# A change to a kernel

A Trainium2 kernel in raw Bass. Each change is traced through the code before it is run; then its result is given, and at the end why.

## The inputs

From the reference program:

~~~python
D_MODEL = 1024
BATCH = 1
SEQ = 512
DEPTH = 2
DEC_BATCH = 8
DEC_SEQ = 8
PAST_LEN = 2048
PAGE_SIZE = 128
N_MIXERS = 2
N_MLA_LAYERS = (DEPTH + N_MIXERS - 1) // N_MIXERS
N_SSM_LAYERS = DEPTH // N_MIXERS
N_HEADS = 16
D_NOPE = 64
D_ROPE = 32
D_V = 64
Q_LORA = 512
KV_LORA = 256
ROPE_THETA = 10000.0
Q_BLOCK = 128
D_IN_MLA = Q_LORA + KV_LORA + D_ROPE
GROUP_SIZE = 16
N_GROUPS = D_MODEL // GROUP_SIZE
STATE_DIM = 64
DT_MIN = 1e-3
DT_MAX = 1e-1
D_FF = 4 * D_MODEL
EPS = 1e-6
kernel_name = "hybrid_mla_s5_decoder_step"
~~~

The reference program's inputs, by name, type and shape:

~~~text
x_prompt: float32 [1, 512, 1024]
x_sample: float32 [8, 8, 1024]
cache_ckv: float32 [1, 160, 128, 256]
cache_kpe: float32 [1, 160, 128, 32]
state_ssm_re: float32 [1, 8, 64, 64]
state_ssm_im: float32 [1, 8, 64, 64]
page_table: int32 [8, 16]
norm_mix: float32 [2, 1024]
norm_mlp: float32 [2, 1024]
norm_final: float32 [1024]
mla_w_in: float32 [1, 1024, 800]
mla_q_norm: float32 [1, 512]
mla_kv_norm: float32 [1, 256]
mla_w_q_up: float32 [1, 512, 1536]
mla_w_kv_up: float32 [1, 256, 2048]
mla_w_o: float32 [1, 1024, 1024]
ssm_a_re: float32 [1, 64, 64]
ssm_a_im: float32 [1, 64, 64]
ssm_log_dt: float32 [1, 64]
ssm_b_re: float32 [1, 64, 64, 16]
ssm_b_im: float32 [1, 64, 64, 16]
ssm_c_re: float32 [1, 64, 16, 64]
ssm_c_im: float32 [1, 64, 16, 64]
ssm_d: float32 [1, 1024]
ssm_w_glu: float32 [1, 1024, 2048]
mlp_w1: float32 [2, 1024, 4096]
mlp_w2: float32 [2, 4096, 1024]
~~~

## The kernel

This version passes the check below. Parts that the changes do not touch are left out, as marked.

~~~python
from contextlib import ExitStack
import math
import concourse.bass as bass
from concourse import mybir
from concourse.alu_op_type import AluOpType as ALU
F32 = mybir.dt.float32
F32R = mybir.dt.float32r
BF16 = mybir.dt.bfloat16
I32 = mybir.dt.int32
ACT = mybir.ActivationFunctionType
AX = mybir.AxisListType
ds = bass.ds
P = 128
D = 1024
KT = D // P
SEQ, DEC_B, DEC_Q = 512, 8, 8
# ... lines 17 to 19 left out
HEADS, NOPE, ROPE, DV = 16, 64, 32, 64
QL_D, KV_D = 512, 256
# ... lines 22 to 25 left out
PAGES, PAGE = 16, 128
PAST = PAGES * PAGE
# ... lines 28 to 46 left out
CREDIT = 1
class Tally:
# ... lines 49 to 55 left out
    def now(self, back=0):
# ... lines 57 to 65 left out
def build(nc, I, O):
    ctx = ExitStack()
    with ctx:
        def sb(name, shape, dt=F32):
            return ctx.enter_context(nc.sbuf_tensor(name, shape, dt))
        def sem(name):
            return ctx.enter_context(nc.semaphore(name))
# ... lines 73 to 98 left out
        stat = sb("stat", [P, 36])
# ... lines 100 to 111 left out
        CN = flat_c.rearrange("p (b n) -> p b n", b=DEC_B)
# ... lines 113 to 125 left out
        SW = PAST + DEC_Q
# ... lines 127 to 135 left out
        kpT3 = cut_view(3 * 256).rearrange("p (a n) -> p a n", a=3)
        S = view(2 * SW).rearrange("p (a n) -> p a n", a=2)
        PT = view(PAST).rearrange("p (g n) -> p g n", g=PAGES)
        OLn = sq[:, 0, 0:256]
        PTN = sq[:, 0, 256:256 + P]
        pages = side[:, 0:8192].rearrange("p (a g n) -> p a g n", a=2, g=PAGES)
# ... lines 142 to 182 left out
        bank23 = ctx.enter_context(nc.psum_tensor("bank23", [P, 2, 512], F32))
        bank45 = ctx.enter_context(nc.psum_tensor("bank45", [P, 2, 512], F32))
        bank67 = ctx.enter_context(nc.psum_tensor("bank67", [P, 2, 512], F32))
        bank6, bank7 = bank67[:, 0, :], bank67[:, 1, :]
# ... lines 187 to 238 left out
        quarter_used = sem("quarter_used")
        qb_ready, qp_ready = sem("qb_ready"), sem("qp_ready")
        ct_done, ct_hi, ct_sb, kt_a, kt_v = sem("ct_done"), sem("ct_hi"), sem("ct_sb"), sem("kt_a"), sem("kt_v")
        sc_done, sc_sb, dm_ready, d_exp = sem("sc_done"), sem("sc_sb"), sem("dm_ready"), sem("d_exp")
        dt_done, dt_a, dt_v, ov_done, ol_sb, olt_done, olt_sb = (
            sem("dt_done"), sem("dt_a"), sem("dt_v"), sem("ov_done"), sem("ol_sb"), sem("olt_done"), sem("olt_sb"))
# ... lines 245 to 272 left out
        R_A, R_B, R_MLP, R_GLU, R_END = 0, 8, [16, 32], 24, 40
# ... lines 274 to 320 left out
        def _(sp):
# ... lines 322 to 353 left out
            c0 = QL_D + KV_D
            sp.dma_start(wraw[:, 2, :, 64:96], w_in[:, :, c0:c0 + 32]).then_inc(w_loaded[2], 16)
            sp.dma_start(wraw[:, 2, :, 96:112], w_in[:, :, c0 + 16:c0 + 32]).then_inc(w_loaded[2], 16)
            sp.dma_start(wraw[:, 2, :, 112:128], w_in[:, :, c0:c0 + 16]).then_inc(w_loaded[2], 16)
            def pair_weights(p):
                for h in range(2):
                    sp.dma_start(wq[:, :, h, 0:HD], w_qup[:, :, ds(p * (2 * HD) + h * HD, HD)]).then_inc(hw_in, 16)
# ... lines 361 to 365 left out
            def chunk_out(c):
# ... lines 367 to 375 left out
                sp.dma_start(BSTD[:, :, ds(c * QC, QC), :], bstc[:, :, :, :]).then_inc(bs_out, 16)
# ... lines 377 to 400 left out
            def load_pages(i, par):
                at = [physical(sp, i, par, g) for g in range(PAGES)]
                for c in range(4):
                    if not isinstance(i, int):
                        sp.wait_ge(quarter_used, i * 8 + (4 * par + c - 7))
# ... lines 406 to 417 left out
            sp.wait_ge(quarter_used, 4 * (DEC_B - 1))
            sp.dma_start(wkvf[:, :, :], w_kvup).then_inc(wkvf_in, 16)
            sp.wait_ge(kp3_sb, DEC_B)
# ... lines 421 to 454 left out
            with sp.Fori(1, 4) as it:
                for s in range(4):
                    load_block(it * 4 + (B_GLU + s), w_glu[:, :, ds(it * (2 * P) + (s // 2) * P + (1 - s % 2) * D, P)],
# ... lines 458 to 468 left out
        def _(pool):
# ... lines 470 to 494 left out
            with pool.Fori(0, PAIRS) as p:
# ... lines 496 to 499 left out
                def chunk_product(n, out, b_re, b_im):
                    shape = [P, QC, n, GS]
                    pw = lambda a: PW[:, 9 * a:9 * a + n, ds(p * QC, QC)].rearrange("p k q -> p q k")\
# ... lines 503 to 510 left out
                t = chunk_product(T, Y, bb[:, 0, ds(p * QC, QC), :], bb[:, 1, ds(p * QC, QC), :])
# ... lines 512 to 519 left out
                t = chunk_product(9, CA, Cp[:, 0, ds(p * QC, QC), :], Cp[:, 1, ds(p * QC, QC), :])
# ... lines 521 to 528 left out
                for j in range(4):
                    g = p * 4 + j
                    pool.dma_start(KP0[:, ds(g, 1), :].rearrange("p o n -> p (o n)"),
                                   I["cache_kpe"][0][ds(physical(pool, 0, 0, g), 1)].rearrange("o p n -> (o p) n"))\
                        .then_inc(keys0_in, 16)
            def load_keys(i, par):
                pool.wait_ge(kp3_sb, i * 2 + (par - 1))
                if not isinstance(i, int):
                    apart(pool)
                for g in range(PAGES):
                    pool.dma_start(KP[:, par, g, :],
                                   I["cache_kpe"][0][ds(physical(pool, i, par, g), 1)].rearrange("o p n -> (o p) n"))\
                        .then_inc(keys_in[par], 16)
            def rest_of_queries(b, par):
                pool.wait_ge(qh_ready, b + 1)
                if not isinstance(b, int):
                    apart(pool)
# ... lines 546 to 554 stand in the diff
                    rest_of_queries(i * 2 + par, par)
                    load_keys(i + 1, par)
            for par in range(2):
                rest_of_queries(DEC_B - 2 + par, par)
            pool.wait_ge(nat_sb, 5)
            pool.dma_start(O["sample_kpe"].rearrange("a b q n -> (a b q) n"), kpeNat[0:NS, BLK, :]).then_inc(out_sem, 16)
            pool.dma_start(O["prompt_kpe"][0, 0].rearrange("(t p) n -> p t n", p=P), kpeNat[:, 0:BLK, :])\
                .then_inc(out_sem, 16)
# ... lines 563 to 567 left out
            pool.dma_start(O["sample_ckv"][0].rearrange("b q n -> q b n"), CN[0:DEC_Q, :, :]).then_inc(out_sem, 16)
# ... lines 569 to 603 left out
        def _(pe):
            for s in (t_done, pv_done, sc_done, dt_done, ov_done, olt_done, uk_done, yt_done, kd_done):
                pe.sem_inc(s, CREDIT)
            def transpose(out, in_, rows=None):
                k = in_.shape[0]
                b = in_.base_partition()
                return pe.transpose(out, in_, ident[b:b + k, b:b + k])
            pe.wait_ge(head_in, 16 * 7)
            transpose(bank45[:, 1, 0:VROWS], vrow[0:VROWS, :]).then_inc(head_done, 1)
            pe.wait_ge(smp_in, 16)
            for k in range(KT):
                ins = transpose(bank45[:, 0, k * NS:(k + 1) * NS], xnat[0:NS, BLK, k * P:(k + 1) * P])
# ... lines 616 to 642 left out
            def turn_c(a):
                for t in range(8):
                    ins = transpose(bank45[0:ST, t // 4, (t % 4) * P:(t % 4 + 1) * P], Cn[:, a, t, :])
                ins.then_inc(c_done, 1)
            def tokens_to_rows(c0, done):
                for j in range(BLK):
                    pe.matmul(bank45[:, 0, j * P:(j + 1) * P], stat[:, c0 + j:c0 + j + 1].to_broadcast([P, P]), ident[:, :],
                              start=True, stop=True)
                pe.matmul(bank45[:, 1, 0:NS], stat[:, c0 + BLK:c0 + BLK + 1].to_broadcast([P, P]), ident[:, 0:NS],
                          start=True, stop=True).then_inc(done, 1)
            def turn_powers():
                pe.wait_ge(powers_ready, 1)
                for a in range(20):
                    ins = transpose(bank45[:, a // 16, (a % 16) * GP:(a % 16) * GP + GP], nat[0:GP, 3 + a, :])
                ins.then_inc(pw_done, 1)
            def sum_squares(n, q_end, src=acc):
                pe.wait_ge(sq_used, q_end)
                for a in range(2):
                    ins = pe.matmul(bank45[:, a, 0:HALF], ones[:, :], src[:, a * HALF:(a + 1) * HALF],
                                    start=True, stop=True)
                ins.then_inc(ss_done, 1)
            def block_mm(n, bank, tokens, first, last, s=None, new=None):
# ... lines 665 to 679 left out
                else:
                    for j, (k, wp, xp) in enumerate(steps):
                        if wp == HI and xp == HI:
                            pe.wait_ge(h_hi, new + k + 1)
                        if xp == LO:
                            pe.wait_ge(*low_part(new, k))
# ... lines 686 to 723 left out
            def unit_scores(p, u):
# ... lines 725 to 727 left out
                bank = score_banks[u % 3]
                pe.matmul(bank[:, 0:n], qT[0:HD, h, blk * P:(blk + 1) * P], kT[0:HD, h, 0:n],
                          start=True, stop=False)
                pe.matmul(bank[:, blk * P:n], ident16[:, :], cmask16[:, :], start=False, stop=True).then_inc(s_done, 1)
            def unit_turn(p, u):
                h, blk = UNITS[u]
                pe.wait_ge(p_sb, p * 8 + (u + 1 + CREDIT))
                for t in range(blk + 1):
                    ins = transpose(bank23[:, u % 2, t * P:(t + 1) * P], probs[u % 3][:, t * P:(t + 1) * P])
                ins.then_inc(t_done, 1)
            def pair_values(p, u):
                blk = UNITS[u][1]
                pe.wait_ge(pt_sb, p * 8 + (u + 2))
                for t in range(blk + 1):
                    for h in range(2):
                        ins = pe.matmul(bank45[64 * h:64 * h + 64, 0, blk * P:(blk + 1) * P],
# ... lines 744 to 746 left out
            def chunk_turn(p):
                pe.wait_ge(y_made, p * 2 + 2 + CREDIT)
                pe.wait_ge(ql_sb, p * 4 + 4 + CREDIT)
                for a, bank in enumerate((bank45[:, 1, :], bank7)):
                    for q in range(QC):
                        ins = transpose(bank[:, q * P:(q + 1) * P], Y[:, a, q, :])
                ins.then_inc(yt_done, 1)
            def chunk_lags(p):
# ... lines 755 to 757 left out
                for q in range(QC):
                    for a in range(2):
                        ins = pe.matmul(bank7[0:2 * GS, q * P:(q + 1) * P],
# ... lines 761 to 764 left out
            with pe.Fori(0, PAIRS) as p:
# ... lines 766 to 775 left out
                for r in range(2):
                    ins = pe.matmul(bank45[:, 0, :], wkv[:, r, 0, :, :].rearrange("p h n -> p (h n)"), ckvT[:, r, 0:SEQ],
# ... lines 778 to 780 left out
                for t in range(BLK):
                    for r in range(2):
                        ins = pe.matmul(bank45[:, 1, t * P:(t + 1) * P], ckvT[:, r, t * P:(t + 1) * P],
                                        wkv[:, r, 1, :, :].rearrange("p h n -> p (h n)"), start=(r == 0), stop=(r == 1))
                ins.then_inc(v_done, 1)
                for h in range(2):
                    for r in range(2):
                        ins = transpose(bank6[0:NOPE, (2 * h + r) * P:(2 * h + r + 1) * P], wkv[:, r, 0, h, :])
# ... lines 789 to 793 left out
                for h in range(2):
                    for r in range(2):
                        ins = pe.matmul(bank7[:, (2 * h + r) * NS:(2 * h + r + 1) * NS], ukT[0:NOPE, 2 * h + r, :],
# ... lines 797 to 816 left out
            def turn_pages(b, par, g):
                first = isinstance(b, int) and b == 0
                if g % 2 == 0 and not first:
                    pe.wait_ge(page_in[par][g // 2], b * 32 + 32 * par)
                if g == 0:
                    if first:
                        pe.wait_ge(page0_in, 16 * PAGES)
                    pe.wait_ge(kp3_sb, b + 1)
                if not (first and g < 2):
# ... lines 826 to 832 stand in the diff
                        ins = transpose(bank01[:, g % 2, r * 256 + j * P:r * 256 + (j + 1) * P],
                                        pages[:, par, 2 * g + j, r * P:(r + 1) * P])
                ins.then_inc(ct_done, 1)
            def group_scores(b, par, g):
                n = DEC_Q if g == 8 else 256
                bank = bank45[:, g % 2, 0:n]
                if g < 8:
                    pe.wait_ge(ct_sb, b * 8 + (g + 1))
                    pe.wait_ge([kt_a, kt_v][g % 2], b * 4 + (g // 2 + 1))
                pe.wait_ge(sc_sb, b * 9 + (g - 1 if g >= 2 else 0) + CREDIT)
                new = b * DEC_Q
                cols = slice(new, new + DEC_Q) if isinstance(b, int) else ds(new, DEC_Q)
                first = True
                for wp, parts in PASSES:
                    for xp in parts:
                        for r in range(2):
                            rhs = cT[g % 3][:, xp, r, :] if g < 8 else ckvN[:, xp, r, cols]
                            pe.matmul(bank, QLb[:, par, wp, r, :], rhs, start=first, stop=False)
                            first = False
                rhs = kpT3[0:3 * ROPE, g % 3, :] if g < 8 else kpeN3[0:3 * ROPE, cols]
                ins = pe.matmul(bank, QP3[0:3 * ROPE, par, :], rhs, start=False, stop=(g < 8))
# ... lines 854 to 904 stand in the diff
            pe.wait_ge(kpe_raw, 1)
            for j in range(BLK):
                if j >= 2:
                    pe.wait_ge(nat_sb, j - 1)
                for r in range(2):
                    transpose(pair[j % 2][:, 0, r * P:(r + 1) * P], ckvT[:, r, j * P:(j + 1) * P])
                transpose(pair[j % 2][:, 0, 256:256 + ROPE], kpR[64:96, j * P:(j + 1) * P]).then_inc(nat_done, 1)
            pe.wait_ge(kd_sb, PAIRS + CREDIT)
            pe.wait_ge(nat_sb, 4)
            transpose(pair[0][0:NS, 0, 0:ROPE], kpR[64:96, SEQ:N]).then_inc(nat_done, 1)
            for j in range(4):
                for b in (2 * j, 2 * j + 1):
                    for r in range(2):
                        dst = [bank45[:, 0, :], bank45[:, 1, :], bank6[:, :], bank7[:, :]][j]
                        ins = transpose(dst[0:DEC_Q, (b % 2) * 256 + r * P:(b % 2) * 256 + (r + 1) * P],
                                        ckvT[:, r, SEQ + b * DEC_Q:SEQ + (b + 1) * DEC_Q])
                ins.then_inc(nat_done, 1)
# ... lines 922 to 937 stand in the diff
                for r in range(2):
                    ins = pe.matmul(bank01[64 * (h % 2):64 * (h % 2) + 64, 0, (h // 2) * NS:(h // 2 + 1) * NS],
                                    wkvf[:, r, h * P + NOPE:(h + 1) * P],
                                    OLT[:, r, :, :].rearrange("p b (q h) -> p b q h", h=HEADS)[:, :, :, h],
                                    start=(r == 0), stop=(r == 1))
            ins.then_inc(os_done, 1)
            for m in range(8):
                pe.wait_ge(tile_free, T_B + m - 1)
                block_mm(B_B + m, pair[(T_B + m) % 2], from_o, True, True, new=R_B if m == 0 else None)
            def mlp(i):
                for half in range(2):
                    n0, t0, z0 = B_MLP[i] + 32 * half, T_MLP[i] + 24 * half, 32 * i + 16 * half
                    with pe.Fori(0, 4) as it:
                        for s in range(4):
                            pe.wait_ge(tile_free, it * 4 + (t0 + s - 1))
                            block_mm(it * 4 + (n0 + s), pair[(t0 + s) % 2], from_h, True, True, (n0 + s) % CUT,
                                     new=R_MLP[i] if half == 0 and s == 0 else None)
# ... lines 955 to 974 left out
            def tokens_down(t):
# ... lines 976 to 978 left out
                for j in range(BLK):
                    transpose(bank45[:, t % 2, j * P:(j + 1) * P], gained[:, t % 2, j * P:(j + 1) * P])
                transpose([bank6, bank7][t % 2][0:NS, 0:P], gained[:, t % 2, SEQ:N]).then_inc(fin_t, 1)
# ... lines 982 to 985 left out
            for a in range(2):
                for t in range(2):
                    ins = transpose(bank6[:, (2 * a + t) * P:(2 * a + t + 1) * P], h0n[:, 2 * a + t, :])
# ... lines 989 to 1025 left out
            def outputs_by_channel(k):
# ... lines 1027 to 1029 left out
                for t in range(T):
                    ins = transpose(bank45[:, t // 4, (t % 4) * NC:(t % 4 + 1) * NC], yblk[0:NC, k % 2, t, :])
# ... lines 1032 to 1035 left out
            for a in range(2):
                for t in range(2):
                    transpose(bank7[:, (2 * a + t) * P:(2 * a + t + 1) * P],
                              XG[:, a, 1 + 4 * t:5 + 4 * t, :].rearrange("p c q -> p (c q)"))
                ins = transpose(bank6[0:GP, a * P:(a + 1) * P], XG[:, a, 0, :])
# ... lines 1041 to 1046 left out
            with pe.Fori(0, 4) as it:
                for s in range(4):
# ... lines 1049 to 1052 left out
                    block_mm(it * 4 + (B_GLU + s), pair[(T_GLU + s) % 2], from_g, True, True, (B_GLU + s) % CUT,
                             new=R_GLU if s == 0 else None)
# ... lines 1055 to 1062 left out
        def _(act):
            for s in (sig_ready, o_sb, p_exp, sc_sb, dt_a, yt_sb):
                act.sem_inc(s, CREDIT)
            def copy(out, in_, scale=1.0):
                return act.activation(out, in_, ACT.Copy, scale=scale)
# ... lines 1068 to 1093 left out
            copy(vecs[:, :], bank45[:, 1, 0:VROWS]).then_inc(head_sb, 1)
            act.wait_ge(head_done, 2)
            copy(xT[:, :, SEQ:N], bank45[:, 0, :].rearrange("p (k n) -> p k n", k=KT)).then_inc(head_sb, 1)
            act.wait_ge(head_sb, 1)
            act.wait_ge(head_sb, 2)
            def square_tokens(t):
                rows = P if t < BLK else NS
                act.activation(xnat[0:rows, t, :], xnat[0:rows, t, :], ACT.Square,
                               accum_out=stat[0:rows, t:t + 1]).then_inc(ssx_ready, 1)
# ... lines 1103 to 1117 left out
            def cut_tokens(dst, ready, r0):
                for k in range(KT):
                    act.wait_ge(ready, r0 + k + 1 if r0 is not None else 1)
                    act.activation(dst[:, k, HI, :], hT[:, k, :], ACT.Copy).then_inc(h_hi, 1)
            for k in range(KT):
                act.wait_ge(tile_done, k + 1)
                copy(xT[:, k, 0:SEQ], bank67[:, k % 2, :]).then_inc(tile_free, 1)
# ... lines 1125 to 1132 left out
            for m in range(6):
# ... lines 1134 to 1143 left out
                if m < 2:
                    copy(halves(ckvT[:, m, :]), src).then_inc(tile_free, 1)
# ... lines 1146 to 1150 left out
                if m == 2:
                    act.wait_ge(r0_stat, 2)
                    act.activation(stat[:, BLK + 1:2 * BLK + 2], stat[:, BLK + 1:2 * BLK + 2], ACT.Sqrt).then_inc(r0_root, 1)
                    act.wait_ge(const_in, 16 * 4)
                    act.wait_ge(head_in, 16 * 7)
                    copy(ident16[:, :], ident[:, :]).then_inc(mask_cut, 1)
                    copy(cmask16[:, :], cmask[:, :]).then_inc(mask_cut, 1)
                if m == 5:
                    act.wait_ge(pw_done, 1)
                    copy(PW[:, 0:16, :].rearrange("p a q -> p (a q)"), bank45[:, 0, :])
                    copy(PW[:, 16:20, :].rearrange("p a q -> p (a q)"), bank45[:, 1, 0:4 * GP]).then_inc(pw_sb, 1)
# ... lines 1162 to 1164 left out
            def unit_exp(p, u):
                n = (UNITS[u][1] + 1) * P
                act.wait_ge(nm_ready, p * 8 + (u + 1))
                act.activation(score_banks[u % 3][:, 0:n], score_banks[u % 3][:, 0:n], ACT.Exp,
                               bias=stat[:, u % 3:u % 3 + 1],
                               accum_out=stat[:, 3 + u % 3:4 + u % 3]).then_inc(p_exp, 1)
            def unit_turned(p, u):
# ... lines 1172 to 1174 left out
                copy(probT[:, u % 2, 0:blk + 1, :].rearrange("p t n -> p (t n)"), bank23[:, u % 2, 0:(blk + 1) * P])\
                    .then_inc(pt_sb, 1)
            def heads_out(p):
                act.wait_ge(pv_done, p * 8 + 8 + CREDIT)
                copy(hT[:, ds(p, 1), 0:SEQ].rearrange("p o n -> p (o n)"), bank45[:, 0, :]).then_inc(o_sb, 2)
            def chunk_turned(p):
                act.wait_ge(yt_done, p + 1 + CREDIT)
                act.wait_ge(bs_out, p * 16 + CREDIT)
                for a, bank in enumerate((bank45[:, 1, :], bank7)):
                    ins = copy(bstc[:, a].rearrange("p q n -> p (q n)"), bank)
                ins.then_inc(yt_sb, 1)
                act.wait_ge(kd_done, p + CREDIT)
                for half in range(2):
                    rows = slice(64 * half, 64 * half + 64)
                    copy(bbD[rows, :, :, GS * half:GS * half + GS], bb[rows, :, ds(p * QC, QC), :]).then_inc(bbD_sb, 1)
            with act.Fori(0, PAIRS) as p:
                act.wait_ge(k_done, p + 1)
                copy(kT[0:NOPE, 0, :], bank45[0:NOPE, 0, :]).then_inc(k_sb, 1)
                copy(kT[0:NOPE, 1, :], bank45[NOPE:P, 0, :]).then_inc(k_sb, 1)
                act.wait_ge(uk_done, p + 1 + CREDIT)
                copy(ukT[0:NOPE, :, :].rearrange("p a n -> p (a n)"), bank6[0:NOPE, :]).then_inc(uk_sb, 1)
# ... lines 1196 to 1204 left out
            for j in range(BLK):
                act.wait_ge(nat_done, j + 1)
                copy(ckvNat[:, j // 2, j % 2, :], pair[j % 2][:, 0, 0:KV_D])
                copy(kpeNat[:, j, :], pair[j % 2][:, 0, KV_D:KV_D + ROPE]).then_inc(nat_sb, 1)
            act.wait_ge(nat_done, 5)
            copy(kpeNat[0:NS, BLK, :], pair[0][0:NS, 0, 0:ROPE]).then_inc(nat_sb, 1)
            for j, src in enumerate((bank45[:, 0, :], bank45[:, 1, :], bank6[:, :], bank7[:, :])):
                act.wait_ge(nat_done, 6 + j)
                copy(CN[0:DEC_Q, 2 * j:2 * j + 2, :].rearrange("p b n -> p (b n)"), src[0:DEC_Q]).then_inc(nat_sb, 1)
            def pages_turned(b, par, g):
                act.wait_ge(ct_done, b * 8 + (g + 1))
                if not (isinstance(b, int) and b == 0 and g < 3):
                    act.wait_ge(sc_done, ring_free(b, g))
                copy(cT[g % 3][:, HI, :, :].rearrange("p r n -> p (r n)"), bank01[:, g % 2, :]).then_inc(ct_hi, 1)
                if g % 2 == 0:
                    copy(kpT3[0:3 * ROPE, g % 3, :], bank23[0:3 * ROPE, 1, 0:256]).then_inc(kt_a, 1)
            def cut_keys(b, par):
                if isinstance(b, int) and b < 2:
                    act.wait_ge(keys0_in, 16 * 2 * PAGES)
                else:
                    act.wait_ge(keys_in[par], b * 128 - 128 * par)
                if not (isinstance(b, int) and b == 0):
                    act.wait_ge(ct_done, b * 8)
                copy(KP3[:, :, 0:2, :], KP[:, par, :, :].unsqueeze(2).to_broadcast([P, PAGES, 2, ROPE])).then_inc(kp3_hi, 1)
            def cut_queries(b, par):
                cols = slice(b * P, (b + 1) * P) if isinstance(b, int) else ds(b * P, P)
# ... lines 1231 to 1287 stand in the diff
                for half in range(2):
                    n0, t0, z0 = B_MLP[i] + 32 * half, T_MLP[i] + 24 * half, 32 * i + 16 * half
                    act.wait_ge(tile_free, t0)
                    with act.Fori(0, 4) as it:
                        for s in range(4):
                            n = it * 4 + (n0 + s)
                            cut_block(n + 1, (n0 + s + 1) % RAW, (n0 + s + 1) % CUT)
# ... lines 1295 to 1303 left out
                    def down(it):
                        for j in range(2):
                            for c in range(2):
                                n = it * 4 + (n0 + 2 * j + c)
                                if isinstance(n, int) and n + 1 == B_END:
# ... lines 1309 to 1328 left out
            def tokens_down(t):
                act.wait_ge(fin_t, t + 1)
                copy(ynat[:, 0:BLK, t * P:(t + 1) * P], bank45[:, t % 2, :].rearrange("p (t n) -> p t n", t=BLK))
                copy(ynat[0:NS, BLK, t * P:(t + 1) * P], [bank6, bank7][t % 2][0:NS, 0:P]).then_inc(fin_sb, 1)
# ... lines 1333 to 1342 left out
            for j in range(11):
# ... lines 1344 to 1346 left out
                copy(Z[:, 1:PC, :, 3 * j:3 * j + n].rearrange("p c a q -> p q a c"), src[:, :, :, 0:PC - 1])
                copy(XF[:, :, :, 3 * j:3 * j + n].rearrange("p c a q -> p q a c"), src[:, :, :, PC - 1:NC])\
                    .then_inc(xs_sb, 1)
            def chunk_outputs(k):
# ... lines 1351 to 1353 left out
                for half in range(2):
                    ins = copy(yblk[0:NC, k % 2, :, :].rearrange("p t (q a o) -> p a q t o", a=2, o=GS)[:, half],
# ... lines 1356 to 1359 left out
            copy(tmpa[:, 1, 0:512], bank7[:, :]).then_inc(f_sb, 1)
            copy(sq[0:GP, 0, 0:2 * P], bank6[0:GP, 0:2 * P]).then_inc(f_sb, 1)
# ... lines 1362 to 1381 left out
            act.activation(stat[:, 35:36], ones[:, 0:1], ACT.Sqrt)
            mlp(1)
            act.wait_ge(var_ready, 4)
            act.activation(stat[:, 0:BLK], stat[:, 0:BLK], ACT.Sqrt)
            act.activation(stat[0:NS, BLK:BLK + 1], stat[0:NS, BLK:BLK + 1], ACT.Sqrt).then_inc(rstd_ready, 1)
# ... lines 1387 to 1389 left out
            for j in (2, 3):
                act.activation(ynat[:, j, :], ynat[:, j, :], ACT.Copy, scale=stat[:, j:j + 1]).then_inc(fin_ya, 1)
        @block.vector
        def _(dve):
            for s in (ql_sb, olt_sb, z_ready, p_sb, kd_sb, dt_v):
                dve.sem_inc(s, CREDIT)
            step = Tally(dstep)
            def own(ins):
                step.add()
                return ins.then_inc(dstep, 1)
            def settle():
                dve.wait_ge(dstep, step.now())
# ... lines 1402 to 1444 left out
            dve.memset(stat[:, 0:BLK + 1], 0.0).then_inc(r0_stat, 1)
# ... lines 1446 to 1527 left out
            dve.tensor_scalar(v0e[:, 0:SEQ], bank45[:, 0, :], EPS / D, EPS * EPS, ALU.mult, ALU.add)
            dve.tensor_scalar(v0e[:, SEQ:N], bank45[:, 1, 0:NS], EPS / D, EPS * EPS, ALU.mult, ALU.add).then_inc(rows_sb, 1)
# ... lines 1530 to 1535 left out
            tt(ropek[64:128, 0:SEQ], ropek[64:128, 0:SEQ], bank45[64:128, 0, :], ALU.mult)
            tt(ropek[64:128, SEQ:N], ropek[64:128, SEQ:N], bank45[64:128, 1, 0:NS], ALU.mult).then_inc(rows_sb, 1)
            powers(4)
            dve.tensor_copy(t1, pi(8)).then_inc(powers_ready, 1)
            def latent_rstd(n, width):
                dve.wait_ge(ss_done, n + 1)
                own(dve.scalar_tensor_tensor(out=halves(rstd[:, :]), in0=bank45[:, :, 0:HALF], scalar=1.0 / width,
# ... lines 1543 to 1558 left out
            bank = in_banks[6 % 3]
            own(tt(halves(tmpa[64:96, 0, :]), bank[64:96, :, 0:HALF], halves(ropek[64:96, :]), ALU.mult))
            tt(halves(tmpa[64:96, 1, :]), bank[96:128, :, 0:HALF], halves(ropek[96:128, :]), ALU.mult)\
# ... lines 1562 to 1576 left out
            def unit_max(p, u):
# ... lines 1578 to 1580 left out
                dve.tensor_reduce(stat[:, u % 3:u % 3 + 1], score_banks[u % 3][:, 0:n], AX.X, ALU.max, negate=True)\
                    .then_inc(nm_ready, 1)
            def unit_scale(p, u):
# ... lines 1584 to 1587 left out
                own(dve.reciprocal(stat[:, 32 + c:33 + c], stat[:, 3 + c:4 + c]))
                settle()
                dve.tensor_scalar(probs[c][:, 0:n], score_banks[c][:, 0:n], stat[:, 32 + c:33 + c], None, ALU.mult)\
                    .then_inc(p_sb, 1)
            with dve.Fori(0, PAIRS) as p:
# ... lines 1593 to 1603 left out
                dve.tensor_copy(V[:, :, :].rearrange("p t n -> p (t n)"), bank45[:, 1, :]).then_inc(v_sb, 1)
                for h in range(2):
                    dve.tensor_copy(QPE[0:ROPE, :].rearrange("p (t h) -> p t h", h=HEADS)[:, :, ds(p * 2 + h, 1)],
                                    qT[64:96, h, SEQ:N].unsqueeze(2)).then_inc(ql_sb, 1)
                dve.wait_ge(ql_done, p + 1)
                for h in range(2):
                    dve.tensor_copy(QL[:, :, :].rearrange("p r (t h) -> p r t h", h=HEADS)[:, :, :, ds(p * 2 + h, 1)],
                                    bank7[:, 2 * h * NS:(2 * h + 2) * NS].rearrange("p (r t o) -> p r t o", r=2, o=1))\
# ... lines 1612 to 1620 left out
                dve.tensor_copy(kdc[0:2 * GS, :, :].rearrange("p q n -> p (q n)"), bank7[0:2 * GS, :]).then_inc(kd_sb, 1)
# ... lines 1622 to 1624 left out
            def rest_of_keys(b, par):
                dve.wait_ge(kp3_hi, b + 1)
                tt(KP3[:, :, 2, :], KP[:, par, :, :], KP3[:, :, 0, :].bitcast(F32), ALU.subtract).then_inc(kp3_sb, 1)
            def rest_of_queries(b, par):
                dve.wait_ge(qh_ready, b + 1)
                cols = slice(b * P, (b + 1) * P) if isinstance(b, int) else ds(b * P, P)
                tt(QP3[ROPE:2 * ROPE, par, :], QPE[0:ROPE, cols], QP3[0:ROPE, par, :].bitcast(F32), ALU.subtract)\
                    .then_inc(qp_ready, 1)
            def rest_of_pages(b, par, g):
                dve.wait_ge(ct_hi, b * 8 + (g + 1))
# ... lines 1635 to 1663 stand in the diff
                dve.wait_ge(ov_done, b + 1 + CREDIT)
# ... lines 1665 to 1693 stand in the diff
            def residual_scaled(m, j, k):
                x = row(xT, m)
                tt(halves(scaled), pair[j][:, :, 0:HALF], halves(rstd[:, :]), ALU.mult).then_inc(part_add, 1)
                dve.wait_ge(part_add, k + 1)
                tt(x, x, scaled, ALU.add).then_inc(tile_free, 1)
            def mlp(i):
                for half in range(2):
# ... lines 1701 to 1714 left out
                    def down(it):
                        for j in range(2):
                            for c in range(2):
                                n = it * 4 + (n0 + 2 * j + c)
                                if isinstance(n, int) and n + 1 == B_END:
# ... lines 1720 to 1756 left out
            dve.tensor_copy(Z[:, PC:NC, :, :].rearrange("p b a q -> p a b q"),
                            bank6[:, :].rearrange("p (a b q) -> p a b q", a=2, b=DEC_B)).then_inc(h0_sb, 1)
# ... lines 1759 to 1776 left out
            at = lambda j: Z1[:, :, ds(j, 1), :, :].rearrange("p s o a q -> p s (o a) q")
# ... lines 1778 to 1782 left out
            end = lambda s: Z[:, ds(s * SPAN, 1), :, :]
# ... lines 1784 to 1850 left out
            dve.reciprocal(stat[0:NS, BLK:BLK + 1], stat[0:NS, BLK:BLK + 1]).then_inc(var_ready, 1)
            dve.wait_ge(rstd_ready, 4)
            dve.wait_ge(fin_sb, KT)
            for j in (0, 1):
                dve.tensor_scalar(ynat[:, j, :], ynat[:, j, :], stat[:, j:j + 1], None, ALU.mult).then_inc(fin_y, 1)
# ... lines 1856 to 1887 left out
    arrays, ins, outs = {}, {}, {}
# ... lines 1889 to 1891 left out
        ins[name] = nc.dram_tensor(f"in_{name}", a.shape, mybir.dt.from_np(a.dtype), kind="ExternalInput").ap()
# ... lines 1893 to 1897 left out
~~~

## The check

Each version is built for the chip and then run in the instruction-level simulator with its race detector on. The run must end, and the outputs must be finite and agree with the reference within bounds. A version can fail by a data race, a semaphore race, a deadlock, NaN or inf, wrong values, a read of memory that it has not written, or a refusal by the build. The simulator fills memory that was never written with NaN and refuses most reads of bytes that still belong to an earlier tile. The race detector takes semaphore waits and drains, with what follows from them, as order. Queue order serves between TensorE's matmuls and transposes, except in the row-tile case below; on another engine it does not order a compute instruction's write after an earlier compute instruction's read, whatever the distance. It also counts as data races, when nothing orders them, two engines on one PSUM bank and 32-partition quadrant, reads included; two matmuls from different row tiles of one tiling mode into one bank and quadrant; and two Pool instructions in which different Q7 cores both read or both write the same 16 partitions, the cores being counted from each operand's start partition. A wait on an engine's compute instruction covers its earlier compute instructions. Most reads of SBUF or PSUM bytes last written under another tensor's name are refused, padding included.

## Change 1, to the kernel above

~~~diff
--- before.py
+++ after.py
@@ -546,9 +546,8 @@
                 q = QL[:, :, b * P:(b + 1) * P] if isinstance(b, int) else QL[:, :, ds(b * P, P)]
                 pool.tensor_tensor(QLb[:, par, LO, :, :], q, QLb[:, par, HI, :, :].bitcast(F32), ALU.subtract)\
                     .then_inc(qb_ready, 1)
-            for b in range(2):
-                rest_of_queries(b, b)
             for par in range(2):
+                rest_of_queries(par, par)
                 load_keys(1, par)
             with pool.Fori(1, DEC_B // 2 - 1) as i:
                 for par in range(2):
@@ -826,7 +825,7 @@
                     pe.wait_ge(ct_sb, b * 8 + (g - 1))
                     pe.wait_ge([kt_a, kt_v][g % 2], b * 4 + g // 2)
                 for j in range(2):
-                    transpose(bank23[0:3 * ROPE, 1 - g % 2, j * P:(j + 1) * P],
+                    transpose([bank23[:, 1, :], bank7][g % 2][0:3 * ROPE, j * P:(j + 1) * P],
                               KP3[:, 2 * g + j, :, :].rearrange("p z n -> p (z n)").bitcast(F32))
                 for j in range(2):
                     for r in range(2):
@@ -854,51 +853,69 @@
                 if g == 8:
                     ins = pe.matmul(bank, ident[:, :], nmask[:, :], start=False, stop=True)
                 ins.then_inc(sc_done, 1)
-            def scores(b, par):
-                turn_pages(b, par, 1)
+            def turn_probs(b, par, j):
+                if j == 0:
+                    pe.wait_ge(d_exp, b + 1)
+                    pe.wait_ge(olt_sb, b + CREDIT)
+                else:
+                    probs_turned(b, j - 1)
+                if j < 4:
+                    for t in range(4):
+                        c0 = (4 * j + t) * P
+                        ins = transpose(bank6[:, t * P:(t + 1) * P], S[:, par, c0:c0 + P])
+                else:
+                    ins = transpose(bank6[0:DEC_Q, 0:P], S[:, par, PAST:PAST + DEC_Q])
+                ins.then_inc(dt_done, 1)
+            def probs_turned(b, j):
+                if j % 2 == 0:
+                    pe.wait_ge(dt_a, b * 3 + (j // 2 + 1) + CREDIT)
+                else:
+                    pe.wait_ge(dt_v, b * 2 + (j // 2 + 1) + CREDIT)
+            def quarter_values(b, par, j):
+                probs_turned(b, j)
+                for g in range(4 * j, 4 * j + 4):
+                    ins = pe.matmul(bank23[:, 0, 0:256], PT[:, g, :], pages[:, par, g, :], start=(g == 0), stop=False)
+                ins.then_inc(quarter_used, 1)
+            def new_values(b):
+                probs_turned(b, 4)
+                new = CN[0:DEC_Q, b, :] if isinstance(b, int) else CN[0:DEC_Q, ds(b, 1), :].rearrange("p o n -> p (o n)")
+                pe.matmul(bank23[:, 0, 0:256], PTN[0:DEC_Q, :], new, start=False, stop=True).then_inc(ov_done, 1)
+            def turn_output(b):
+                pe.wait_ge(ol_sb, b + 1)
+                for r in range(2):
+                    ins = transpose(bank6[:, r * P:(r + 1) * P], OLn[:, r * P:(r + 1) * P])
+                ins.then_inc(olt_done, 1)
+            def phase(now, old=None, following=None):
+                b, par = now
                 pe.wait_ge(qb_ready, b + 1)
                 pe.wait_ge(qp_ready, b + 1)
                 for g in range(9):
                     if g + 2 < 8:
                         turn_pages(b, par, g + 2)
                     group_scores(b, par, g)
-            def values(b, par, following=None):
-                def turn(j):
-                    bank = [bank6, bank7][j % 2]
-                    if j == 1:
-                        pe.wait_ge(dt_v, b * 2 + CREDIT)
-                    if j >= 2:
-                        probs_turned(j - 2)
-                    if j < 4:
-                        for t in range(4):
-                            c0 = (4 * j + t) * P
-                            ins = transpose(bank[:, t * P:(t + 1) * P], S[:, par, c0:c0 + P])
-                    else:
-                        ins = transpose(bank[0:DEC_Q, 0:P], S[:, par, PAST:PAST + DEC_Q])
-                    ins.then_inc(dt_done, 1)
-                def probs_turned(j):
-                    if j % 2 == 0:
-                        pe.wait_ge(dt_a, b * 3 + (j // 2 + 1) + CREDIT)
-                    else:
-                        pe.wait_ge(dt_v, b * 2 + (j // 2 + 1) + CREDIT)
-                pe.wait_ge(d_exp, b + 1)
-                pe.wait_ge(olt_sb, b + CREDIT)
-                turn(0)
+                    if old is not None:
+                        if g in (1, 2, 3, 5):
+                            turn_probs(*old, {1: 0, 2: 1, 3: 2, 5: 3}[g])
+                        if g in (2, 4, 6):
+                            quarter_values(*old, {2: 0, 4: 1, 6: 2}[g])
+                        if g == 6:
+                            turn_probs(*old, 4)
+                        if g == 7:
+                            quarter_values(*old, 3)
+                            new_values(old[0])
+                    if following is not None and g == 7:
+                        turn_pages(*following, 0)
+                if old is not None:
+                    turn_output(old[0])
+                if following is not None:
+                    turn_pages(*following, 1)
+            def last_values(b, par):
+                turn_probs(b, par, 0)
                 for j in range(4):
-                    turn(j + 1)
-                    probs_turned(j)
-                    for g in range(4 * j, 4 * j + 4):
-                        ins = pe.matmul(bank23[:, 0, 0:256], PT[:, g, :], pages[:, par, g, :], start=(g == 0), stop=False)
-                    ins.then_inc(quarter_used, 1)
-                probs_turned(4)
-                new = CN[0:DEC_Q, b, :] if isinstance(b, int) else CN[0:DEC_Q, ds(b, 1), :].rearrange("p o n -> p (o n)")
-                pe.matmul(bank23[:, 0, 0:256], PTN[0:DEC_Q, :], new, start=False, stop=True).then_inc(ov_done, 1)
-                if following is not None:
-                    turn_pages(*following, 0)
-                pe.wait_ge(ol_sb, b + 1)
-                for r in range(2):
-                    ins = transpose(bank6[:, r * P:(r + 1) * P], OLn[:, r * P:(r + 1) * P])
-                ins.then_inc(olt_done, 1)
+                    turn_probs(b, par, j + 1)
+                    quarter_values(b, par, j)
+                new_values(b)
+                turn_output(b)
             pe.wait_ge(o_sb, 2 * PAIRS + CREDIT)
             pe.wait_ge(ql_sb, 4 * PAIRS + CREDIT)
             pe.wait_ge(h_ready, H_CKV + 2)
@@ -922,16 +939,13 @@
             pe.wait_ge(nat_sb, 9)
             pe.wait_ge(new_sb, 2)
             turn_pages(0, 0, 0)
-            scores(0, 0)
-            turn_pages(1, 1, 0)
+            turn_pages(0, 0, 1)
+            phase((0, 0), None, (1, 1))
             with pe.Fori(0, DEC_B // 2 - 1) as i:
-                scores(i * 2 + 1, 1)
-                values(i * 2, 0, (i * 2 + 2, 0))
-                scores(i * 2 + 2, 0)
-                values(i * 2 + 1, 1, (i * 2 + 3, 1))
-            scores(DEC_B - 1, 1)
-            values(DEC_B - 2, 0)
-            values(DEC_B - 1, 1)
+                phase((i * 2 + 1, 1), (i * 2, 0), (i * 2 + 2, 0))
+                phase((i * 2 + 2, 0), (i * 2 + 1, 1), (i * 2 + 3, 1))
+            phase((DEC_B - 1, 1), (DEC_B - 2, 0))
+            last_values(DEC_B - 1, 1)
             pe.wait_ge(olt_sb, DEC_B + CREDIT)
             pe.wait_ge(wkvf_in, 16)
             for h in range(HEADS):
@@ -1231,57 +1245,61 @@
                 copy(QP3[0:ROPE, par, :], QPE[0:ROPE, cols])
                 copy(QP3[2 * ROPE:3 * ROPE, par, :], QPE[0:ROPE, cols])
                 copy(QLb[:, par, HI, :, :], QL[:, :, cols]).then_inc(qh_ready, 1)
-            def scores(b, par):
-                pages_turned(b, par, 0)
-                pages_turned(b, par, 1)
+            def score_copy(b, par, g):
+                if g == 0:
+                    act.wait_ge(dt_done, b * 5 - 5 + CREDIT if not isinstance(b, int) else
+                                max(b - 1, 0) * 5 + CREDIT)
+                n = DEC_Q if g == 8 else 256
+                act.wait_ge(sc_done, b * 9 + (g + 1) + CREDIT)
+                copy(S[:, par, g * 256:g * 256 + n], bank45[:, g % 2, 0:n]).then_inc(sc_sb, 1)
+            def phase(now, old=None, following=None):
+                if old is not None:
+                    softmax(*old)
                 for g in range(9):
                     if g + 2 < 8:
-                        pages_turned(b, par, g + 2)
-                    if g == 0:
-                        act.wait_ge(dt_done, b * 5 - 5 + CREDIT if not isinstance(b, int) else
-                                    max(b - 1, 0) * 5 + CREDIT)
-                    n = DEC_Q if g == 8 else 256
-                    act.wait_ge(sc_done, b * 9 + (g + 1) + CREDIT)
-                    copy(S[:, par, g * 256:g * 256 + n], bank45[:, g % 2, 0:n]).then_inc(sc_sb, 1)
+                        pages_turned(*now, g + 2)
+                    score_copy(*now, g)
+                    if old is not None and g in (1, 3, 6):
+                        probs_out(old[0], {1: 0, 3: 2, 6: 4}[g])
+                    if following is not None:
+                        if g == 5:
+                            cut_keys(*following)
+                        if g == 6:
+                            cut_queries(*following)
+                        if g == 7:
+                            pages_turned(*following, 0)
+                if following is not None:
+                    pages_turned(*following, 1)
             def softmax(b, par):
                 act.wait_ge(dm_ready, b + 1)
                 act.activation(S[:, par, :], S[:, par, :], ACT.Exp, bias=stat[:, 24 + par:25 + par],
                                accum_out=stat[:, 26 + par:27 + par]).then_inc(d_exp, 1)
-            def values(b, par, following=None):
-                act.wait_ge(ov_done, b + CREDIT)
-                for j in (0, 2, 4):
-                    act.wait_ge(dt_done, b * 5 + (j + 1) + CREDIT)
-                    if j < 4:
-                        copy(PT[:, 4 * j:4 * j + 4, :].rearrange("p g n -> p (g n)"), bank6[:, :]).then_inc(dt_a, 1)
-                    else:
-                        copy(PTN[0:DEC_Q, :], bank6[0:DEC_Q, 0:P]).then_inc(dt_a, 1)
-                    if following is not None and j == 0:
-                        cut_keys(*following)
-                    if following is not None and j == 2:
-                        cut_queries(*following)
+            def probs_out(b, j):
+                if j == 0:
+                    act.wait_ge(ov_done, b + CREDIT)
+                act.wait_ge(dt_done, b * 5 + (j + 1) + CREDIT)
+                if j < 4:
+                    copy(PT[:, 4 * j:4 * j + 4, :].rearrange("p g n -> p (g n)"), bank6[:, :]).then_inc(dt_a, 1)
+                else:
+                    copy(PTN[0:DEC_Q, :], bank6[0:DEC_Q, 0:P]).then_inc(dt_a, 1)
             act.wait_ge(ql_sb, 4 * PAIRS + CREDIT)
             cut_keys(0, 0)
             copy(ckvN[:, HI, :, :], ckvT[:, :, SEQ:N])
             for z in range(3):
                 ins = copy(kpeN3[ROPE * z:ROPE * z + ROPE, :], kpR[64:96, SEQ:N])
             ins.then_inc(new_hi, 1)
-            for b in range(2):
-                cut_queries(b, b)
+            cut_queries(0, 0)
             cut_block(B_B)
-            scores(0, 0)
-            cut_keys(1, 1)
-            softmax(0, 0)
+            pages_turned(0, 0, 0)
+            pages_turned(0, 0, 1)
+            phase((0, 0), None, (1, 1))
             with act.Fori(0, DEC_B // 2 - 1) as i:
-                scores(i * 2 + 1, 1)
-                values(i * 2, 0, (i * 2 + 2, 0))
-                softmax(i * 2 + 1, 1)
-                scores(i * 2 + 2, 0)
-                values(i * 2 + 1, 1, (i * 2 + 3, 1))
-                softmax(i * 2 + 2, 0)
-            scores(DEC_B - 1, 1)
-            values(DEC_B - 2, 0)
+                phase((i * 2 + 1, 1), (i * 2, 0), (i * 2 + 2, 0))
+                phase((i * 2 + 2, 0), (i * 2 + 1, 1), (i * 2 + 3, 1))
+            phase((DEC_B - 1, 1), (DEC_B - 2, 0))
             softmax(DEC_B - 1, 1)
-            values(DEC_B - 1, 1)
+            for j in (0, 2, 4):
+                probs_out(DEC_B - 1, j)
             act.wait_ge(os_done, 1)
             copy(hT[:, :, SEQ:N], bank01[:, 0, :].rearrange("p (k n) -> p k n", k=KT)).then_inc(os_sb, 1)
             def mlp(i):
@@ -1635,29 +1653,22 @@
                 tt(cT[g % 3][:, LO, :, :].rearrange("p r n -> p (r n)"), bank01[:, g % 2, :],
                    cT[g % 3][:, HI, :, :].rearrange("p r n -> p (r n)").bitcast(F32), ALU.subtract).then_inc(ct_sb, 1)
                 if g % 2 == 1:
-                    dve.tensor_copy(kpT3[0:3 * ROPE, g % 3, :], bank23[0:3 * ROPE, 0, 0:256]).then_inc(kt_v, 1)
-            def scores(b, par):
-                rest_of_pages(b, par, 0)
-                rest_of_pages(b, par, 1)
-                for g in range(9):
-                    if g + 2 < 8:
-                        rest_of_pages(b, par, g + 2)
-                    n = DEC_Q if g == 8 else 256
-                    dve.wait_ge(sc_sb, b * 9 + (g + 1) + CREDIT)
-                    own(dve.tensor_reduce(stat[:, 6 + 9 * par + g:7 + 9 * par + g], S[:, par, g * 256:g * 256 + n],
-                                          AX.X, ALU.max))
-                settle()
-                dve.tensor_reduce(stat[:, 24 + par:25 + par], stat[:, 6 + 9 * par:15 + 9 * par], AX.X, ALU.max,
-                                  negate=True).then_inc(dm_ready, 1)
-            def values(b, par, following=None):
-                dve.wait_ge(ov_done, b + CREDIT)
-                for j in (1, 3):
-                    dve.wait_ge(dt_done, b * 5 + (j + 1) + CREDIT)
-                    dve.tensor_copy(PT[:, 4 * j:4 * j + 4, :].rearrange("p g n -> p (g n)"), bank7[:, :]).then_inc(dt_v, 1)
-                    if following is not None and j == 1:
-                        rest_of_keys(*following)
-                if following is not None:
-                    rest_of_queries(*following)
+                    dve.tensor_copy(kpT3[0:3 * ROPE, g % 3, :], bank7[0:3 * ROPE, 0:256]).then_inc(kt_v, 1)
+            def group_max(b, par, g):
+                n = DEC_Q if g == 8 else 256
+                dve.wait_ge(sc_sb, b * 9 + (g + 1) + CREDIT)
+                own(dve.tensor_reduce(stat[:, 6 + 9 * par + g:7 + 9 * par + g], S[:, par, g * 256:g * 256 + n],
+                                      AX.X, ALU.max))
+                if g == 8:
+                    settle()
+                    dve.tensor_reduce(stat[:, 24 + par:25 + par], stat[:, 6 + 9 * par:15 + 9 * par], AX.X, ALU.max,
+                                      negate=True).then_inc(dm_ready, 1)
+            def probs_out(b, j):
+                if j == 1:
+                    dve.wait_ge(ov_done, b + CREDIT)
+                dve.wait_ge(dt_done, b * 5 + (j + 1) + CREDIT)
+                dve.tensor_copy(PT[:, 4 * j:4 * j + 4, :].rearrange("p g n -> p (g n)"), bank6[:, :]).then_inc(dt_v, 1)
+            def latent_out(b, par):
                 dve.wait_ge(d_exp, b + 1)
                 own(dve.reciprocal(stat[:, 28 + par:29 + par], stat[:, 26 + par:27 + par]))
                 settle()
@@ -1665,29 +1676,51 @@
                 dve.wait_ge(olt_done, b + CREDIT)
                 dve.tensor_scalar(OLn[:, :], bank23[:, 0, 0:256], stat[:, 28 + par:29 + par], None, ALU.mult)\
                     .then_inc(ol_sb, 1)
+            def latent_turned(b):
                 dve.wait_ge(olt_done, b + 1 + CREDIT)
                 out = OLT[:, :, b, :] if isinstance(b, int) else OLT[:, :, ds(b, 1), :].rearrange("p r o n -> p r (o n)")
                 dve.tensor_copy(out, bank6[:, 0:256].rearrange("p (r n) -> p r n", r=2)).then_inc(olt_sb, 1)
+            def phase(now, old=None, following=None):
+                for g in range(9):
+                    if g + 2 < 8:
+                        rest_of_pages(*now, g + 2)
+                    group_max(*now, g)
+                    if old is not None:
+                        if g in (2, 5):
+                            probs_out(old[0], {2: 1, 5: 3}[g])
+                        if g == 7:
+                            latent_out(*old)
+                    if following is not None:
+                        if g == 5:
+                            rest_of_keys(*following)
+                        if g == 6:
+                            rest_of_queries(*following)
+                        if g == 7:
+                            rest_of_pages(*following, 0)
+                if old is not None:
+                    latent_turned(old[0])
+                if following is not None:
+                    rest_of_pages(*following, 1)
             rest_of_keys(0, 0)
             dve.wait_ge(new_hi, 1)
             tt(ckvN[:, LO, :, :], ckvT[:, :, SEQ:N], ckvN[:, HI, :, :].bitcast(F32), ALU.subtract).then_inc(new_sb, 1)
             tt(kpeN3[2 * ROPE:3 * ROPE, :], kpR[64:96, SEQ:N], kpeN3[2 * ROPE:3 * ROPE, :].bitcast(F32), ALU.subtract)\
                 .then_inc(new_sb, 1)
-            for b in range(2):
-                rest_of_queries(b, b)
+            rest_of_queries(0, 0)
             cut_rest(B_B)
-            scores(0, 0)
-            rest_of_keys(1, 1)
+            rest_of_pages(0, 0, 0)
+            rest_of_pages(0, 0, 1)
+            phase((0, 0), None, (1, 1))
             with dve.Fori(0, DEC_B // 2 - 1) as i:
                 step.enter(i, 2 * (9 + 1))
-                scores(i * 2 + 1, 1)
-                values(i * 2, 0, (i * 2 + 2, 0))
-                scores(i * 2 + 2, 0)
-                values(i * 2 + 1, 1, (i * 2 + 3, 1))
+                phase((i * 2 + 1, 1), (i * 2, 0), (i * 2 + 2, 0))
+                phase((i * 2 + 2, 0), (i * 2 + 1, 1), (i * 2 + 3, 1))
                 step.leave(DEC_B // 2 - 1)
-            scores(DEC_B - 1, 1)
-            values(DEC_B - 2, 0)
-            values(DEC_B - 1, 1)
+            phase((DEC_B - 1, 1), (DEC_B - 2, 0))
+            for j in (1, 3):
+                probs_out(DEC_B - 1, j)
+            latent_out(DEC_B - 1, 1)
+            latent_turned(DEC_B - 1)
             def residual(m, j):
                 x = row(xT, m)
                 tt(halves(x), halves(x), pair[j][:, :, 0:HALF], ALU.add).then_inc(tile_free, 1)
~~~

### Trace

1. The diff, in order.
   - Pool: the second `rest_of_queries` now stands between the two `load_keys(1, par)` calls. It touches `QLb`, `qb_ready`, `kp3_sb`.
   - PE `turn_pages`: key transposes of odd groups go to `bank7`, not `bank23[:, 0]`; even groups stay in `bank23[:, 1]`.
   - PE: `scores`/`values` become one `phase`. It interleaves batch b's scores with batch b-1's values, and all probability transposes now use `bank6`.
   - ACT: the same interleaving. `cut_keys` and `cut_queries` run one batch ahead, at g = 5 and 6.
   - DVE: odd key copies read `bank7`, `dt_v` copies read `bank6`, and maxima, values and following pages interleave.

2. Pool. `rest_of_queries(1, 1)` waits `qh_ready` >= 2. ACT raises it in phase 0 at g = 6. Could Pool block something ACT needs first? ACT at g = 5 runs `cut_keys(1, 1)`, which waits `keys0_in`, issued earlier. Batch 2 keys come from `load_keys(1, 0)`, which needs only `kp3_sb` >= 1. `load_keys(1, 1)` needs `kp3_sb` >= 2 (DVE, phase 0, g = 5) and serves phase 2. `load_keys(2, 0)` needs 3, reached in phase 1, and serves phase 3. In the loop `keys_in[0]` must be 2·128 = 256 for batch 2, which is 16 pages of 16; batch 3 needs 384 - 128 = 256. These close.

3. Key banks. Is `bank7` free at the first odd group? Its last reader is the ACT copy into `CN`; `pe.wait_ge(nat_sb, 9)` covers 4 + 1 + 4 copies. Later odd groups wait `kt_v` >= b·4 + g//2: g = 3 needs group 1 copied, and g = 1 of batch b needs all four of b-1. The DVE copy reads `bank7[0:3 * ROPE, 0:256]`, exactly what the two transposes write. Even groups wait on `kt_a` alike. The old `bank7` probability traffic is gone, and ACT never reads that bank here.

4. `bank6` for batch b. Turn 0 waits `olt_sb` >= b + 1, so the previous output has been copied. Turn j waits for copy j-1: turn 1 on `dt_a` 3b+2, turn 2 on `dt_v` 2b+2, turn 3 on `dt_a` 3b+3, turn 4 on `dt_v` 2b+3. `turn_output` follows `new_values`, which waits copy 4 at `dt_a` 3b+4. Each write follows the sole reader of the previous contents, so there is no PSUM conflict.

5. Does interleaving break the accumulation in `bank23[:, 0]`? It starts at page 0, and key transposes, scores and page transposes go to `bank23[:, 1]`/`bank7`, `bank45` and `bank01`. The Trainium skill's PSUM page says `first_mm` clears only the 2 KiB bank in the quadrants written. The group keeps its bits. The next group's overwrite comes after `turn_output` waited `ol_sb` b+1, hence after DVE's read.

6. Deadlock, a middle phase with now = 3, old = 2, following = 4.
   - ACT starts with `softmax(2)`, needing `dm_ready` 3 from the end of DVE's previous phase. That phase's tail on DVE needs `olt_done` and `ct_hi`, met by PE `turn_output` and `turn_pages(3, 1)` and by ACT's page copy before its softmax.
   - g = 1: PE turn 0 needs `d_exp` 3; ACT copy 0 follows.
   - g = 2: PE turn 1 needs ACT copy 0; DVE copies it at its g = 2. PE turn 2 at g = 3 then goes, and ACT copies it at g = 3.
   - g = 5: PE turn 3 needs that copy; DVE copies it before `rest_of_keys(4)`. ACT `cut_keys(4)` waits `ct_done` 32, which PE reaches with `turn_pages(3, 1, 7)` at g = 5, before scores 5.
   - g = 6: PE quarter 2, then turn 4; ACT copies it.
   - g = 7: PE quarter 3, `new_values`, then `turn_pages(4, 0, 0)`, which needs `kp3_sb` 5 (DVE g = 5) and `ct_sb` 31. DVE `latent_out(2)` needs `ov_done` 4, already issued.
   - g = 8: scores 8 needs `sc_sb` 27 + 7 + 1, that is copies 0 to 6.
   No cycle appears.

7. The ring across batches: `ring_free` is left out. Could ACT reuse `cT[0]` at g = 7 too early? Its last reader is scores 6 of now, and ACT's own `score_copy` 7 already waited `sc_done` beyond that. For following group 1, slot 1 was read by scores 7, and `score_copy` 8 came before. Should `ring_free` ask for all nine groups, PE can still issue scores 8, as step 6 shows. DVE follows through `ct_hi`. `kpT3` obeys the same chain.

8. `cut_queries(following)` overwrites the parity slot of batch now-1. ACT had waited for all nine of that batch's `sc_done` increments; PE had waited `qb_ready` and `qp_ready`, so the Pool and DVE reads are ordered too. PE's next phase waits both at b + 1, raised from the g = 6 cut. Who writes batch 1's slots? ACT at g = 6 of phase 0, then Pool and DVE.

9. `KP3` is overwritten after `ct_done` b·8, so all eight earlier transposes are done. DVE's third part waits `kp3_hi`. PE waits `kp3_sb` b+1 only at g = 0, sufficient for groups 1 to 7.

10. `S` and `stat`. `score_copy(b, par, 0)` waits `dt_done` (b-1)·5 + 1: all turns of batches 0 to b-2. For int b = 7 it is 31, the same formula. `stat[:, 24 + par]` and the nine maxima are rewritten after a `sc_sb` wait whose ACT source followed `dm_ready`. `stat[:, 26 + par]` is rewritten after `dm_ready` of a phase later than its reciprocal. `stat[:, 28 + par]` is protected by the `olt_done` wait in `latent_turned`.

11. `PT`, `PTN`: ACT j = 0 and DVE j = 1 both wait `ov_done` b+1, the previous batch's last value product. DVE's Tally: each loop phase has nine maxima and one reciprocal, 20 per trip, matching `step.enter(i, 2 * (9 + 1))`. The skill's Vector page warns that the DRAIN after every DVE op does not make a dependent `[P,1]` read safe; `settle()` stands before both dependent reads.

12. Pages. SP reloads quarter c of batch b at `quarter_used` >= 4b + c - 7, meaning quarter c of b-2. `turn_pages(4, 0, 0)` at g = 7 of phase 3 needs quarter 0 of batch 2, used at g = 2. `page_in` values are 64 for batches 1 and 2, and 128 for 3.

13. Tail. Phase (7, 6), then ACT softmax and copies 0, 2, 4; DVE copies 1, 3; PE `last_values`: turn 4 waits copy 3, quarter 3 follows, then output. `olt_sb` reaches 9. One change: `quarter_used` 28 now arrives before scores 8 of batch 7, so SP may load `wkvf` sooner. The declaration of `wkvf` and the loads after it are left out. Its use as 2 × 2048 words equals one `pages` parity, and batch 6's half is finished at that point. The printed lines show no conflict.

14. Weighing. No fault follows from any step. The riskiest new access is the reuse of one `bank6` by ACT, DVE and PE within a batch; `probs_turned(b, j - 1)` closes it, and `olt_sb` closes the wrap. The remaining doubt is the storage reused after the earlier `quarter_used` 28. The forecast is a pass.

Verdict before the run: it passes the check (chance of passing: 85 in 100).

### Result

The version passed the check. It also gave the right result on a Trainium2 chip.

## Why change 1 passed

A near version failed with a data race:

~~~text
PsumBankConflict: PSUM bank conflict (core 0): Activation READ(bank23) and the earlier PE WRITE(bank23) both use PSUM bank 3, partitions 0-31, and nothing orders them: the earlier instruction is PE instruction #1312 and engine Activation is only synchronized with PE instructions through #1310.
Prior Instruction I-4038 :  PE Matmult out=[dt.float32@bank23_set+896:[[1024, 96], [1, 128]]] in=[dt.float32@ident_set:[[128, 128], [1, 128]], dt.float32@arena_parts_49_set+8608:[[18432, 128], [1, 96]]] start_tensor_calc=True stop_tensor_calc=True is_transpose=True tile_size=(128, 128) tile_position=(0, 0) 
[cut]
~~~

From that version to this one:

~~~diff
--- before.py
+++ after.py
@@ -826,5 +826,5 @@
                     pe.wait_ge([kt_a, kt_v][g % 2], b * 4 + g // 2)
                 for j in range(2):
-                    transpose(bank23[0:3 * ROPE, 1, (2 * (g % 2) + j) * P:(2 * (g % 2) + j + 1) * P],
+                    transpose([bank23[:, 1, :], bank7][g % 2][0:3 * ROPE, j * P:(j + 1) * P],
                               KP3[:, 2 * g + j, :, :].rearrange("p z n -> p (z n)").bitcast(F32))
                 for j in range(2):
@@ -855,18 +855,15 @@
                 ins.then_inc(sc_done, 1)
             def turn_probs(b, par, j):
-                bank = [bank6, bank7][j % 2]
                 if j == 0:
                     pe.wait_ge(d_exp, b + 1)
                     pe.wait_ge(olt_sb, b + CREDIT)
-                elif j == 1:
-                    pe.wait_ge(dt_v, b * 2 + CREDIT)
                 else:
-                    probs_turned(b, j - 2)
+                    probs_turned(b, j - 1)
                 if j < 4:
                     for t in range(4):
                         c0 = (4 * j + t) * P
-                        ins = transpose(bank[:, t * P:(t + 1) * P], S[:, par, c0:c0 + P])
+                        ins = transpose(bank6[:, t * P:(t + 1) * P], S[:, par, c0:c0 + P])
                 else:
-                    ins = transpose(bank[0:DEC_Q, 0:P], S[:, par, PAST:PAST + DEC_Q])
+                    ins = transpose(bank6[0:DEC_Q, 0:P], S[:, par, PAST:PAST + DEC_Q])
                 ins.then_inc(dt_done, 1)
             def probs_turned(b, j):
@@ -1657,5 +1654,5 @@
                    cT[g % 3][:, HI, :, :].rearrange("p r n -> p (r n)").bitcast(F32), ALU.subtract).then_inc(ct_sb, 1)
                 if g % 2 == 1:
-                    dve.tensor_copy(kpT3[0:3 * ROPE, g % 3, :], bank23[0:3 * ROPE, 1, 256:512]).then_inc(kt_v, 1)
+                    dve.tensor_copy(kpT3[0:3 * ROPE, g % 3, :], bank7[0:3 * ROPE, 0:256]).then_inc(kt_v, 1)
             def group_max(b, par, g):
                 n = DEC_Q if g == 8 else 256
@@ -1671,5 +1668,5 @@
                     dve.wait_ge(ov_done, b + CREDIT)
                 dve.wait_ge(dt_done, b * 5 + (j + 1) + CREDIT)
-                dve.tensor_copy(PT[:, 4 * j:4 * j + 4, :].rearrange("p g n -> p (g n)"), bank7[:, :]).then_inc(dt_v, 1)
+                dve.tensor_copy(PT[:, 4 * j:4 * j + 4, :].rearrange("p g n -> p (g n)"), bank6[:, :]).then_inc(dt_v, 1)
             def latent_out(b, par):
                 dve.wait_ge(d_exp, b + 1)
~~~

The key transposes are the easiest place to break. PE turns group g+1 while ACT or DVE still copies group g, because `pe.wait_ge([kt_a, kt_v][g % 2], b * 4 + g // 2)` waits only for the last copy of the same parity. Neighbouring groups therefore need different banks. `transpose([bank23[:, 1, :], bank7][g % 2]...` gives them that: ACT alone reads the even one, DVE the odd one.

The near version put both parities in `bank23[:, 1]`. Its message names a write at offset 896 = 512 + 384, which is `(2 * (g % 2) + j) * P` with g odd and j = 1. ACT's read of `bank23` is likely the even group's `kt_a` copy: disjoint columns, same bank 3, partitions 0-31, and ACT synchronized only through #1310, not #1312.

The deciding rule, in the check and the message, is that two unordered engines may not share a bank and quadrant. The Trainium skill's PSUM page states the same hazard for the chip, disjoint columns included. The original kernel used `bank23[:, 0]` for odd keys; the interleaved value sums now occupy it. Freeing `bank7` required all probability turns to go through `bank6`, where `probs_turned(b, j - 1)` makes each turn wait for the previous copy and `olt_sb` covers the next batch.

The trace in hindsight. Step 3 decided it, with step 4 for the price paid in `bank6`: even keys in `bank23[:, 1]`, odd keys in `bank7`, one reader each. The counts hold: `dt_a` 3b+2, 3b+3, 3b+4; `dt_v` 2b+2, 2b+3; `nat_sb` 9; `page_in` 64, 64, 128; 20 Tally steps per trip. Step 14 ranked `bank6` riskiest, while the near run broke at the key banks that step 3 had closed. Step 7 rests on the unprinted `ring_free` and step 13 on the unprinted `wkvf` storage; the pass in the simulator and the right result on the chip show no fault from either.

To carry over. When an interleaving lets PE fill one buffer while another engine drains its neighbour, check that the two lie in different PSUM banks (or quadrants), since disjoint columns of one bank still conflict, and check what the freed bank's old users now wait for.
